# A change to a kernel

A Trainium2 kernel in raw Bass. Each change is traced through the code before it is run; then its result is given, and at the end why.

## The inputs

From the reference program:

~~~python
D_MODEL = 1024
BATCH = 1
SEQ = 512
DEPTH = 1
N_HEADS = 8
HEAD_DIM = 64
ATTN_WIDTH = N_HEADS * HEAD_DIM
MOBA_BLOCK = 256
MOBA_TOPK = 3
Q_CHUNK = 128
POOL_WINDOWS = (2, 4, 8, 16)
N_POOL_GROUPS = len(POOL_WINDOWS)
POOL_WIDTH = D_MODEL // 2
POOL_GROUP_IN = POOL_WIDTH // N_POOL_GROUPS
POOL_GROUP_OUT = D_MODEL // N_POOL_GROUPS
N_BRANCHES = 2
IN_PROJ_WIDTH = 3 * ATTN_WIDTH + POOL_WIDTH + N_BRANCHES * D_MODEL
N_EXPERT_GROUPS = 4
EXPERTS_PER_GROUP = 8
N_EXPERTS = N_EXPERT_GROUPS * EXPERTS_PER_GROUP
TOP_K_INNER = 2
EXPERT_HIDDEN = 256
N_ADA = 6
EPS = 1e-6
kernel_name = "hybrid_moba_pool_hiermoe_adaln"
_drawn_inputs = setup_inputs
def setup_inputs(seed: int = 0) -> dict:
    key = jax.random.key(seed)
    ks = jax.random.split(key, 24)
    f32 = jnp.float32
    L, D = DEPTH, D_MODEL
    def nrm(k, shape, s):
        return jax.random.normal(k, shape, f32) * s
    return {
        "x": nrm(ks[0], (BATCH, SEQ, D), 1.0),
        "c": nrm(ks[1], (BATCH, D), 1.0),
        "w_ada": nrm(ks[2], (L, D, N_ADA * D), 0.5 * D ** -0.5),
        "b_ada": nrm(ks[3], (L, N_ADA * D), 0.01),
        "norm1": 1.0 + nrm(ks[4], (L, D), 0.05),
        "w_in": nrm(ks[5], (L, D, IN_PROJ_WIDTH), D ** -0.5),
        "q_norm": 1.0 + nrm(ks[6], (L, HEAD_DIM), 0.05),
        "k_norm": 1.0 + nrm(ks[7], (L, HEAD_DIM), 0.05),
        "w_attn_up": nrm(ks[8], (L, ATTN_WIDTH, D), ATTN_WIDTH ** -0.5),
        "w_pool": nrm(ks[9], (L, N_POOL_GROUPS, POOL_GROUP_IN, POOL_GROUP_OUT), POOL_GROUP_IN ** -0.5),
        "pool_scale": 1.0 + nrm(ks[10], (L, D), 0.1),
        "w_out": nrm(ks[11], (L, D, D), D ** -0.5),
        "norm2": 1.0 + nrm(ks[12], (L, D), 0.05),
        "w_router_g": nrm(ks[13], (L, D, N_EXPERT_GROUPS), D ** -0.5),
        "b_router_g": nrm(ks[14], (L, N_EXPERT_GROUPS), 0.01),
        "w_router_e": nrm(ks[15], (L, D, N_EXPERTS), D ** -0.5),
        "b_router_e": nrm(ks[16], (L, N_EXPERTS), 0.01),
        "w1": nrm(ks[17], (L, N_EXPERT_GROUPS, EXPERTS_PER_GROUP, D, EXPERT_HIDDEN), D ** -0.5),
        "w3": nrm(ks[18], (L, N_EXPERT_GROUPS, EXPERTS_PER_GROUP, D, EXPERT_HIDDEN), D ** -0.5),
        "w2": nrm(ks[19], (L, N_EXPERT_GROUPS, EXPERTS_PER_GROUP, EXPERT_HIDDEN, D), EXPERT_HIDDEN ** -0.5),
    }
def setup_inputs(seed=0):
    import zlib
    import numpy as np
    out = dict(_drawn_inputs(seed))
    spreads = {}
    factors = {'b_ada': 4.5,
     'norm1': 5.324,
     'q_norm': 8.0,
     'k_norm': 8.0,
     'pool_scale': 3.319,
     'norm2': 3.939,
     'b_router_g': 8.0,
     'b_router_e': 8.0}
    for name, (base, spread) in spreads.items():
        noise = np.random.default_rng([zlib.crc32(name.encode()), seed]).standard_normal(out[name].shape)
        drawn = base * np.exp(spread * noise) if base else spread * noise
        out[name] = __import__('jax').numpy.asarray(drawn.astype(out[name].dtype))
    for name, factor in factors.items():
        out[name] = (out[name] * factor).astype(out[name].dtype)
    return out
~~~

## The kernel

This version passes the check below. Parts that the changes do not touch are left out, as marked.

~~~python
from contextlib import ExitStack
import concourse.bass as bass
from concourse import mybir
F32 = mybir.dt.float32
F32R = mybir.dt.float32r
BF16 = mybir.dt.bfloat16
I32 = mybir.dt.int32
ALU = mybir.AluOpType
ACT = mybir.ActivationFunctionType
AX = mybir.AxisListType
P = 128
T, D = 512, 1024
TT, KT = T // P, D // P
HEADS, HD = 8, 64
AW = HEADS * HD
HP = AW // P
PW = D // 2
WINDOWS = (2, 4, 8, 16)
NG, EPG = 4, 8
E = NG * EPG
F = 256
FT = F // P
SLOTS = 64
PAIRS = E // 2
MAXB = 2 * T // SLOTS
EPS = 1e-6
# ... lines 27 to 32 stand in the diff
def hybrid_trunk(nc, x, c, w_ada, b_ada, norm1, w_in, q_norm, k_norm, w_attn_up, w_pool, pool_scale, w_out,
                 norm2, w_router_g, b_router_g, w_router_e, b_router_e, w1, w3, w2, out):
    x_v = x.rearrange("b (t p) d -> (b t) p d", p=P)
    out_v = out.rearrange("b (t p) d -> (b t) p d", p=P)
    ada_v = w_ada.rearrange("l (p k) n -> (l p) k n", k=KT)
# ... lines 38 to 43 left out
    w2_v = w2.rearrange("l g e (p k) n -> (l g e) p (k n)", k=FT)
    xn2_d = nc.dram_tensor("xn2_scratch", (T, D), F32).ap()
    mod_d = nc.dram_tensor("mod_scratch", (2, D), F32).ap()
    y_d = nc.dram_tensor("y_scratch", (2 * T, D), F32).ap()
    y2_d = nc.dram_tensor("y_overflow", (2 * T, D), F32).ap()
    ctx = ExitStack()
    with ctx:
        def sb(name, shape, dt=F32):
            return ctx.enter_context(nc.sbuf_tensor(name, shape, dt))
        def sem(name):
            return ctx.enter_context(nc.semaphore(name))
        bank = ctx.enter_context(nc.psum_tensor("bank", [P, 8, CH], F32))
        xs = sb("xs", [P, TT, D])
        hT_at = nc.sbuf_base
        hT = sb("hT", [P, KT, T])
        late_at = nc.sbuf_base
        late = sb("late", [P, 2 * 6144])
        g1b = sb("g1b", [P, D])
        g2b = sb("g2b", [P, D])
        arena_at = nc.sbuf_base
        arena = sb("arena", [P, 4 * 6144])
        ROUTE = 3 * TT * E + 4 * E + 2 * TT
        route = sb("route", [P, ROUTE])
        acc = sb("acc", [P, 2, D])
        probs = sb("probs", [P, 2, 2, CH])
        ident = sb("ident", [P, P])
        ones = sb("ones", [P, P])
        identb = sb("identb", [P, P], BF16)
        maskb = sb("maskb", [P, P], BF16)
        lowb = sb("lowb", [P, P], BF16)
        onesb = sb("onesb", [P, P], BF16)
        fold = sb("fold", [P, SLOTS])
        wr = sb("wr", [P, KT, NG + E])
        br = sb("br", [1, NG + E])
        cols = sb("cols", [P, 12, KT])
        ab1 = sb("ab1", [P, 2, KT])
        ab2 = sb("ab2", [P, 2, KT])
        xrel = sb("xrel", [P, 2 * TT])
        xv = sb("xv", [P, 8])
        cth = cols[:, 10, :]
        recip = sb("recip", [P, 16])
        qkg = sb("qkg", [P, 2])
        st = sb("st", [P, 64])
        ss = sb("ss", [P, 2, 2, 8])
        nhalf = sb("nhalf", [P, 8])
        tokc = sb("tokc", [P, TT, 2], BF16)
        tokb = sb("tokb", [P, TT, 2], BF16)
        gidx = sb("gidx", [P, PAIRS], I32)
        sidx = sb("sidx", [P, PAIRS], I32)
        slotv = sb("slotv", [P, PAIRS, 4])
        iotas = sb("iotas", [P, 128])
        xtab = sb("xtab", [P, MAXB + 1], I32)
        cw = sb("cw", [P, 2, TT])
# ... lines 97 to 102 stand in the diff
        wH, wL = wHL[:, 0], wHL[:, 1]
        cH = nc.alloc_sbuf_tensor_at("w_in_chunk_high", [P, KT, CH], F32R, offset=late_at + 4 * 8192)
        cL = nc.alloc_sbuf_tensor_at("w_in_chunk_low", [P, KT, CH], F32R, offset=arena_at + 4 * 14336)
        aH = nc.alloc_sbuf_tensor_at("attn_high", [P, HP, T], F32R, offset=arena_at + 4 * 22528)
        aL = nc.alloc_sbuf_tensor_at("attn_low", [P, HP, T], F32R, offset=arena_at + 4 * 16384)
# ... lines 108 to 112 left out
        oL = nc.alloc_sbuf_tensor_at("w_out_low", [P, 2, KT, CH], F32R, offset=late_at)
        oH0 = nc.alloc_sbuf_tensor_at("w_out_high_0", [P, KT, CH], F32R, offset=arena_at + 4 * 8192)
        oH1a = nc.alloc_sbuf_tensor_at("w_out_high_1a", [P, KT // 2, CH], F32R, offset=arena_at + 4 * 6144)
        oH1b = nc.alloc_sbuf_tensor_at("w_out_high_1b", [P, KT // 2, CH], F32R, offset=arena_at + 4 * 16384)
# ... lines 117 to 120 left out
        def carve(base, start, *shape):
            n = 1
            for s in shape:
                n *= s
            v = base[:, start:start + n]
            names = "abcd"[:len(shape)]
            if len(shape) == 1:
                return v
            return v.rearrange(f"p ({' '.join(names)}) -> p {' '.join(names)}", **dict(zip(names[1:], shape[1:])))
# ... lines 130 to 133 left out
        slot = [carve(AR, 0, 4096), OU[:, 0:4096], OU[:, 4096:8192], carve(AR, 4096, 4096),
                carve(AR, 18432, 4096)]
        qT = carve(AR, 8192, HP, T)
        kT = carve(AR, 10240, HP, T)
        vt = carve(AR, 12288, TT, AW)
        pT = carve(AR, 14336, 4, T)
        attnT = carve(AR, 16384, HP, T)
        sg = carve(AR, 18432, KT, T)
        qn = carve(AR, 22528, 2, AW)
        PT = carve(AR, 22528, 2, 2, TT, P)
# ... lines 144 to 146 left out
        rows = [acc[:, v, 0:CH] for v in range(2)]
# ... lines 148 to 151 left out
        IDX_GROUPS = [range(0, 2), range(2, 4), range(4, PAIRS)]
# ... lines 153 to 156 left out
        PR = probs[:, :, :, :].rearrange("p a b c -> p (a b c)")
        xg = [HT[:, 0:D], HT[:, D:2 * D]]
        xgT = [carve(HT, 3072, KT, P), carve(HT, 2048, KT, P)]
        xg_of = lambda q: PR[:, D:2 * D] if q == 1 else xg[q % 2]
        xgT_of = lambda q: carve(PR, 0, KT, P) if q == 0 else xgT[q % 2]
        place0 = carve(g1b[:, :], 0, TT, 2, SLOTS)
        place = []
        for qs, starts in zip(IDX_GROUPS, ([g1b[:, 512 + 128 * t:] for t in range(TT)],
                                           [HT[:, 128 * t:] for t in range(TT)],
                                           [acc[:, 1, :], HT[:, 3072:], g1b[:, :], PR[:, 0:]])):
            e_ = 2 * len(qs)
            place.append([b[:, 0:e_ * SLOTS // 2].bitcast(BF16).rearrange("p (e s) -> p e s", e=e_) for b in starts])
        c32 = carve(PR, 1024, KT, 32)
        vecs = PR[0:32, 1280:1280 + P]
        halves = xv[:, 6:8]
        mod_rows = route[:, 0:CH]
        mod_cols = cols[:, 10:12, :]
        absb = carve(PR, 0, 2, CH)
        hs = [carve(g1b[:, :], 768, F), carve(g1b[:, :], 512, F)]
        hidT = carve(g1b[:, :], 0, 2, FT, P)
        th = carve(g1b[:, :], 0, 2, FT, SLOTS)
        sl = carve(g1b[:, :], 256, 2, FT, SLOTS)
        hid = carve(g1b[:, :], 512, 2, FT, SLOTS)
        iota_s = iotas[:, 0:SLOTS]
        iota_e = iotas[:, 64:64 + E]
        iota_g = iotas[:, 96:96 + NG]
# ... lines 183 to 189 stand in the diff
        iota_t = HT[:, 0:T]
        sm = ones[:, :]
        cws, toks = sm[:, 0:LAST], sm[:, LAST:2 * LAST]
        cwe, cwr = (sm[:, a:a + TT * 2 * LAST].rearrange("p (t e) -> p t e", t=TT) for a in (4, 20))
        cparts = sm[:, 36:60].bitcast(BF16).rearrange("p (t e c) -> p t e c", t=TT, c=3)
        RT = acc[:, :, :].rearrange("p a b -> p (a b)")
        def worker(base, size):
            used = [0]
            def take(*shape):
# ... lines 199 to 203 left out
                return carve(base, used[0] - n, *shape)
            return take
        work = worker(RT, 2 * D)
        geq, goh, gdif, gexp, gpen = (work(TT, NG) for _ in range(5))
        gbest, gscore, gsum, best1, best2, score1, edif = (work(TT) for _ in range(7))
        em, eq1, maskf, rm = (work(TT, E) for _ in range(4))
        maskm = work(TT * E // 2).bitcast(BF16).rearrange("p (t e) -> p t e", t=TT)
        sums = work(TT * PAIRS * 2).bitcast(BF16).rearrange("p (t q c) -> p t q c", t=TT, q=PAIRS)
        tokg = work(PAIRS)
        work = worker(route[:, :], ROUTE)
        oh1, oh2, rk = (work(TT, E) for _ in range(3))
        cnt = work(E)
# ... lines 216 to 222 stand in the diff
                  ("ada", 2, 1), ("in", 2), ("ada", 3, 0), ("ada", 3, 1), ("in", 3), ("ada", 4, 0), ("in", 6),
                  ("ada", 4, 1), ("in", 7), ("ada", 5, 0), ("in", 4), ("ada", 5, 1), ("in", 5), ("up",),
                  ("out", 0), ("out", 1)]
        SLOT = [0, 1, 2, 3, 0, 1, 2, 4, 0, 2, 4, 1, 0, 0, 1, 1, 0, 0, 1, 1, 0, 1, 2]
        at = {k: n for n, k in enumerate(CHUNKS)}
# ... lines 228 to 255 left out
        hT_act = sem("hT_act")
        ada_used = sem("ada_used")
        ada_rows_done = sem("ada_rows_done")
        ada_rows_out = sem("ada_rows_out")
        ada_cols_done = sem("ada_cols_done")
# ... lines 261 to 268 stand in the diff
        cL_ready = sem("cL_ready")
        hT_used = sem("hT_used")
        hH_ready = sem("hH_ready")
        hL_ready = sem("hL_ready")
        mH_ready = sem("mH_ready")
# ... lines 274 to 308 left out
        exp_out = sem("exp_out")
        mask_ready = sem("mask_ready")
        rank_ready = sem("rank_ready")
        place_ready = sem("place_ready")
        idx_psum = sem("idx_psum")
# ... lines 314 to 320 stand in the diff
        x0_done = sem("x0_done")
        xgT_ready = sem("xgT_ready")
        xgT_act = sem("xgT_act")
        ab_done = sem("ab_done")
        hs_ready = sem("hs_ready")
# ... lines 326 to 329 left out
        y_done = sem("y_done")
# ... lines 331 to 341 left out
        x_zeros = sem("x_zeros")
        y2_zeroed = sem("y2_zeroed")
        x_all_stored = sem("x_all_stored")
        y2_loaded = sem("y2_loaded")
        x_added = sem("x_added")
# ... lines 347 to 355 stand in the diff
        x_rows = sem("x_rows")
        x_rowsT = sem("x_rowsT")
        x_in = sem("x_in")
        x_ab = sem("x_ab")
        x_ab_drained = sem("x_ab_drained")
# ... lines 361 to 371 left out
        def overflow_count(eng):
            eng.wait_ge(xtab_ready, 1)
            return eng.value_load(xtab[0:1, MAXB:MAXB + 1], min_val=0, max_val=MAXB)
        def overflow_blocks(eng, n, body, before=None, after=None):
# ... lines 376 to 382 left out
        def all_pairs(step, before_last=None, near_end=None):
            for q in range(PAIRS):
                if q == PAIRS - RING // 2 and before_last:
# ... lines 386 to 393 left out
        side_no = {k: n for n, k in enumerate(SIDE)}
# ... lines 395 to 406 left out
        def _(sp):
            sp.dma_start(cols[:, C_, :], c.rearrange("b (p k) -> (b p) k", k=KT)).then_inc(c_loaded, 16)
            for n, k in enumerate(CHUNKS):
                if n == 1:
                    for t in range(TT):
                        sp.dma_start(xs[:, t, :], x_v[t]).then_inc(x_loaded[t], 16)
                if n >= 4:
# ... lines 414 to 417 left out
                    elif old[0] == "in":
                        units = 4 * (IN.index(old) + 1)
                        if units <= U_K:
                            sp.wait_ge(unit_done, units)
                        elif units <= U_P:
                            sp.wait_ge(cL_ready, KT * IN.index(old))
                        else:
                            sp.wait_ge(wL_ready, units - U_P)
                    elif old in ADA_NOW:
                        sp.wait_ge(ada_rows_done, ADA_NOW.index(old) + 1)
                    else:
                        sp.wait_ge(ada_used, ADA.index(old) + 1)
                if k == ("out", 1):
                    sp.wait_ge(side_done, len(SIDE))
                if k[0] == "ada":
                    src = ada_v[:, 4 * k[2]:4 * k[2] + 4, D * k[1]:D * (k[1] + 1)]
                    dst = slot[SLOT[n]].rearrange("p (k n) -> p k n", k=4)
                    if k == ADA_NOW[-1]:
                        sp.dma_start(dst[:, 0:2], src[:, 0:2]).then_inc(first_half_loaded, 16)
                        dst, src = dst[:, 2:4], src[:, 2:4]
                elif k[0] == "in":
                    src = win_v[:, :, CH * k[1]:CH * (k[1] + 1)]
                    dst = slot[SLOT[n]].rearrange("p (k n) -> p k n", k=KT)
                elif k[0] == "up":
                    src = wup_v
                    dst = slot[SLOT[n]].rearrange("p (k n) -> p k n", k=HP)
                else:
                    src = wout_v[:, :, CH * k[1]:CH * (k[1] + 1)]
                    dst = slot[SLOT[n]].rearrange("p (k n) -> p k n", k=KT)
                sp.dma_start(dst, src).then_inc(slot_loaded[SLOT[n]], 16)
            sp.wait_ge(side_drained, len(SIDE))
            def load13(e, s):
                sp.dma_start(w13[s][:, 0].rearrange("p k f -> p (k f)"), w1_v[e]).then_inc(w13_loaded[s], 16)
                sp.dma_start(w13[s][:, 1].rearrange("p k f -> p (k f)"), w3_v[e]).then_inc(w13_loaded[s], 16)
            def load13_half(e, s, half):
                n = KT * F // 2
                for w, src in enumerate((w1_v, w3_v)):
# ... lines 455 to 503 stand in the diff
            def rows_of(table, done):
                for t in range(TT):
                    sp.dma_start(yg[:, t], table[2 * P * t:2 * P * (t + 1), :].rearrange("(p j) d -> p j d", j=2)
                                 ).then_inc(done[t], 16)
            def overflow_zeros():
                sp.wait_ge(x_zeros, 1)
                sp.dma_start(y2_d.rearrange("(p n) d -> p n d", p=P),
                             ysb[1].unsqueeze(1).broadcast_to([P, 2 * T // P, D])).then_inc(y2_zeroed, 16)
            def overflow_rows():
                sp.wait_ge(x_all_stored, 1)
                for t in range(TT):
                    sp.dma_start(yg[:, t], y2_d[2 * P * t:2 * P * (t + 1), :].rearrange("(p j) d -> p j d", j=2)
                                 ).then_inc(y2_loaded, 16)
                sp.wait_ge(x_added, TT)
            for i in range(3):
                sp.wait_ge(y_stored[i], 16 * len(range(i, STORED, 3)))
            rows_of(y_d, yg_loaded)
            n_over = overflow_count(sp)
            sp.wait_ge(y_done, PAIRS)
            overflow_blocks(sp, n_over, overflow, overflow_zeros, overflow_rows)
            for n in range(2 * TT):
                t, w = n % TT, slice(CH * (n // TT), CH * (n // TT + 1))
                sp.wait_ge(out_ready, n + 1)
                sp.dma_start(out_v[t][:, w], xs[:, t, w]).then_inc(out_stored, 16)
            sp.wait_ge(out_stored, 16 * 2 * TT)
        @block.tensor
        def _(pe):
# ... lines 531 to 618 left out
            def side(*k):
# ... lines 620 to 627 left out
                if k[0] in ("g1", "g2"):
                    pe.wait_ge(ada_used, 2 if k[0] == "g1" else 8)
                    last = mm(bank[:, b, :], ones[:, :], acc[:, k[0] == "g2", CH * k[1]:CH * (k[1] + 1)],
# ... lines 631 to 638 left out
                elif k[0] == "cols":
                    v = k[1]
                    pe.wait_ge(ada_used, 4 if v else 6)
                    for h in range(2):
                        r = 64 * v + 32 * h
                        last = mm(bank[r:r + 32, b, :], ones[:, 0:32], acc[:, v, CH * h:CH * (h + 1)],
# ... lines 645 to 656 left out
            def ada_rows(v, part_half):
                n = 2 * v + part_half
                w = slot[n].rearrange("p (k n) -> p k n", k=4)
                for kk in range(4):
# ... lines 661 to 665 left out
                    for h in range(2):
                        r = 64 * h + 32 * (k % 2)
                        last = mm(bank[r:r + 32, 7, :], c32[:, k, :], w[:, kk, CH * h:CH * (h + 1)],
# ... lines 669 to 676 left out
            def keep_warm(count, b, first=0, n=CH):
# ... lines 678 to 747 left out
            def router(t):
# ... lines 749 to 751 left out
                for k in range(KT):
                    mm(o, h2T[:, t % 2, k, :], wr[:, k, :], start=k == 0, stop=False)
# ... lines 754 to 801 left out
            def slot_sums(g, pairs=None):
                pe.wait_ge(place_ready, g + 1)
                for q in pairs or IDX_GROUPS[g]:
                    for t in range(TT):
                        e = 2 * (q - IDX_GROUPS[g][0])
# ... lines 807 to 809 left out
                    if q >= STORED:
                        i = q - STORED
                        for t in range(TT):
                            e = 2 * (q - IDX_GROUPS[g][0])
# ... lines 814 to 817 left out
                if q == IDX_GROUPS[g][-1]:
                    last.then_inc(idx_psum, 1)
# ... lines 820 to 835 left out
            def gate_up(q):
                slots = [(2 * q + x) % RING for x in range(2)]
                if q in (RING // 2, RING // 2 + 1):
                    pe.wait_ge(w13_first[q - RING // 2], 64)
                for s in slots:
                    pe.wait_ge(w13_loaded[s], 32 * (2 * q // RING + 1))
# ... lines 842 to 846 left out
                for k in range(KT):
# ... lines 848 to 852 left out
                    for x, s in enumerate(slots):
# ... lines 854 to 862 left out
                    if q == 1 and k >= KT - 3:
                        n = 4 * (k - KT + 3)
                        slot_sums(2, IDX_GROUPS[2][n:n + 4])
                    if q >= 1 and k == (KT - 1 if q == 1 else 3):
                        hidden_transposes(q - 1)
                last.then_inc(ab_done, 1)
            def hidden_transposes(q):
                pe.wait_ge(hs_ready, q + 1)
                if q >= 2:
                    pe.wait_ge(hid_ready, q - 1)
                for ft in range(FT):
                    last = nc.tensor.transpose(bank[:, 4 + q % 2, P * ft:P * (ft + 1)], hs[q % 2][:, ft:F:FT],
# ... lines 875 to 894 stand in the diff
            def step(q):
                gate_up(q)
                if 1 <= q < PAIRS - 1:
                    gather_transposes(q + 1)
                if q >= 1:
                    down(q - 1)
            def spread(q, n):
                i, t, w = q - STORED, n % TT, slice(CH * (n // TT), CH * (n // TT + 1))
# ... lines 903 to 913 left out
            all_pairs(step, near_end=lambda: counts.append(overflow_count(pe)))
# ... lines 915 to 926 left out
            def overflow(b):
# ... lines 928 to 948 left out
                for w in range(2):
                    for ft in range(FT):
                        last = mm(bank[:, 4, SLOTS * (2 * w + ft):SLOTS * (2 * w + ft + 1)],
                                  absb[:, 0, F * w + ft:F * (w + 1):FT], fold[:, :], start=True, stop=True)
                last.then_inc(x_st, 1)
                pe.wait_ge(x_hid, b + 1)
# ... lines 955 to 961 stand in the diff
        def _(act):
            sc = nc.scalar
            act.dma_start(vecs[0:KT, :], norm1.rearrange("b (k p) -> (b k) p", p=P)).then_inc(small_loaded, 16)
            act.dma_start(vecs[KT:32, :], b_ada.rearrange("l (k p) -> (l k) p", p=P)[0:32 - KT]).then_inc(small_loaded, 16)
            act.dma_start(cols[:, N2, :], norm2.rearrange("b (p k) -> (b p) k", k=KT)).then_inc(small_loaded, 16)
# ... lines 967 to 1019 left out
            for u in range(UNITS):
# ... lines 1021 to 1048 left out
                if u == 0:
                    act.dma_start(g1b[:, :], b_ada[0, 2 * D:3 * D].partition_broadcast(P)).then_inc(g_bias_loaded, 16)
                    act.dma_start(g2b[:, :], b_ada[0, 5 * D:6 * D].partition_broadcast(P)).then_inc(g_bias_loaded, 16)
# ... lines 1052 to 1121 left out
            def modulate_gathered(q):
                if q >= 1:
                    act.wait_ge(xt_ready, q + 1)
                if q >= 2:
                    act.wait_ge(ab_done, q - 1)
# ... lines 1127 to 1135 left out
            def hidden_tanh(q):
                act.wait_ge(ab_done, q + 1)
# ... lines 1138 to 1140 left out
            def hidden_copy(q):
                act.wait_ge(hT_done, q + 1)
                if q >= 2:
                    act.wait_ge(y_done, q - 1)
                sc.copy(hidT[:, q % 2].rearrange("p f s -> p (f s)"),
                        bank[:, 4 + q % 2, 0:FT * P]).then_inc(hid_ready, 1)
# ... lines 1147 to 1154 left out
            def y_high(i, h):
                w = slice(CH * h, CH * (h + 1))
# ... lines 1157 to 1159 left out
            def near_end():
                counts.append(overflow_count(act))
# ... lines 1162 to 1170 left out
            def overflow(b):
# ... lines 1172 to 1174 left out
                sc.activation(th[:, 0].rearrange("p f s -> p (f s)"), bank[:, 4, 0:FT * SLOTS],
# ... lines 1176 to 1178 left out
        def _(dve):
# ... lines 1180 to 1208 left out
            v.memset(PR[:, 1024:1280], 0.0)
# ... lines 1210 to 1217 left out
            v.tensor_scalar(st[:, 4:8], st[:, 0:4], 1.0 / D, EPS, ALU.mult, ALU.add).then_inc(x_var, 1)
# ... lines 1219 to 1223 left out
            def norm_cols(src, nrow, dst, jb_scale, jb_shift, done):
                link(v.tensor_tensor(dst[:, 1, :], src[:, 8:16], cols[:, BA + jb_shift, :], ALU.add))
                link(v.tensor_tensor(dst[:, 0, :], src[:, 0:8], cols[:, BA + jb_scale, :], ALU.add))
                v.scalar_tensor_tensor(out=dst[:, 0, :], in0=dst[:, 0, :], scalar=1.0, in1=cols[:, nrow, :],
# ... lines 1228 to 1246 left out
            def chunk_low(i, ks):
                w = slot[slot_of(IN[i])].rearrange("p (k n) -> p k n", k=KT)
                for k in ks:
                    dve.wait_ge(cH_ready, KT * (i - 1) + k + 1)
                    v.tensor_tensor(cL[:, k, :], w[:, k, :], cH[:, k, :].bitcast(F32),
                                    ALU.subtract).then_inc(cL_ready, 1)
            def weights_low(u):
                dve.wait_ge(wH_ready, u - U_P + 1)
                v.tensor_tensor(wL[:, u % 2], unit_weights(u), wH[:, u % 2].bitcast(F32),
                                ALU.subtract).then_inc(wL_ready, 1)
# ... lines 1257 to 1273 left out
            def qk_gain(u):
                dve.wait_ge(qkT_ready, u + 1)
                dst = (qT if u < 4 else kT)[:, :, P * (u % 4):P * (u % 4 + 1)]
                g = qkg[:, 0:1] if u < 4 else qkg[:, 1:2]
                v.tensor_scalar(dst, bank[:, 4 + u % 2, :].rearrange("p (j q) -> p j q", j=HP), g, None,
# ... lines 1279 to 1295 left out
            def side(*k):
# ... lines 1297 to 1299 left out
                if k[0] in ("g1", "g2"):
                    g = (g1b if k[0] == "g1" else g2b)[:, CH * k[1]:CH * (k[1] + 1)]
                    dve.wait_ge(g_bias_loaded, 32)
                    v.tensor_tensor(g, bank[:, b, :], g, ALU.add).then_inc(side_drained, 1)
                elif k[0] == "cols":
                    r = slice(64 * k[1], 64 * (k[1] + 1))
                    v.tensor_copy(mod_rows[r], bank[r, b, :]).then_inc(side_drained, 1)
# ... lines 1307 to 1323 left out
            def rows_low(ks):
                for k in ks:
# ... lines 1326 to 1330 left out
                    v.tensor_tensor(hL[:, k, :], hT[:, k, :], hH[:, k, :].bitcast(F32),
                                    ALU.subtract).then_inc(hL_ready, 1)
# ... lines 1333 to 1336 left out
            for u in range(UNITS):
# ... lines 1338 to 1354 left out
                    qk_scale(u)
                if u in (0, 1):
                    chunk_low(1, range(4 * u, 4 * u + 4))
                if u in (7, 9):
                    side("g1", u // 2 - 3)
# ... lines 1360 to 1366 stand in the diff
                if u == U_GA + 2:
                    side("cols", 0)
                if u in (28, 30):
                    side("g2", (u - 28) // 2)
                if U_P <= u + 1 < UNITS:
# ... lines 1372 to 1376 left out
            def out_weights_low(h, ks):
                w = slot[slot_of(("out", h))].rearrange("p (k n) -> p k n", k=KT)
                for k in ks:
                    dve.wait_ge(oH_ready, KT * h + k + 1)
                    v.tensor_tensor(oL[:, h, k, :], w[:, k, :], w_out_high(h, k).bitcast(F32),
                                    ALU.subtract).then_inc(oL_ready, 1)
            def merged_low(m):
                dve.wait_ge(mH_ready, m + 1)
                v.tensor_tensor(mL[:, m, :], mergedT[:, m, :], mH[:, m, :].bitcast(F32),
                                ALU.subtract).then_inc(mL_ready, 1)
# ... lines 1387 to 1392 left out
            def residual(t, h):
                n = t + TT * h
                dve.wait_ge(yo_done, n + 1)
                w = slice(CH * h, CH * (h + 1))
# ... lines 1397 to 1412 left out
            for t in range(TT + 1):
# ... lines 1414 to 1417 left out
                if t < TT:
                    dve.wait_ge(x_sq, TT + t + 1)
                    v.tensor_scalar(st[:, 40 + t:41 + t], st[:, 8 + t:9 + t], 1.0 / D, EPS, ALU.mult,
# ... lines 1421 to 1428 left out
            S4, S32 = [P, TT, NG], [P, TT, E]
            lg = bank[:, 6, 0:TT * 36].rearrange("p (t n) -> p t n", t=TT)
            gl, el = lg[:, :, 0:NG], lg[:, :, NG:NG + E]
# ... lines 1432 to 1438 left out
            v.tensor_tensor(gdif, gl, bc(gbest, S4, 2), ALU.subtract).then_inc(exp_in, 1)
# ... lines 1440 to 1445 left out
            first_max(em, best1, E, iota_e, S32, eq1, score1, oh1)
# ... lines 1447 to 1449 left out
            first_max(em, best2, E, iota_e, S32, eq1, score1, oh2)
            v.tensor_tensor(maskm, oh1, oh2, ALU.add).then_inc(mask_ready, 1)
            v.tensor_tensor(edif, best2, best1, ALU.subtract).then_inc(exp_in, 1)
# ... lines 1453 to 1456 left out
            ranks = bank[:, 7, 0:TT * E].rearrange("p (t e) -> p t e", t=TT)
            link(v.scalar_tensor_tensor(out=rm.rearrange("p t e -> p (t e)"), in0=bank[:, 7, 0:TT * E],
# ... lines 1459 to 1463 left out
            def one_hot(g, ts):
                qs = IDX_GROUPS[g]
# ... lines 1466 to 1471 left out
            def indices(g):
                a, b = IDX_GROUPS[g][0], IDX_GROUPS[g][-1] + 1
                dve.wait_ge(idx_psum, g + 1)
                link(v.tensor_copy(slotv[:, a:b, :], idx_bank(g)[:, 4 * a:4 * b].rearrange("p (q c) -> p q c", c=4)))
                v.scalar_tensor_tensor(out=gidx[:, a:b], in0=slotv[:, a:b, 0], scalar=float(OUT_OF_BOUNDS),
                                       in1=slotv[:, a:b, 1], op0=ALU.add, op1=ALU.add).then_inc(idx_ready, 1)
                link(v.scalar_tensor_tensor(out=tokg[:, a:b], in0=slotv[:, a:b, 0], scalar=float(OUT_OF_BOUNDS),
# ... lines 1479 to 1483 left out
                if g < len(IDX_GROUPS) - 1:
                    last.then_inc(sidx_ready, 1)
            def weights_of_last():
                es, S = slice(2 * STORED, E), [P, TT, 2 * LAST]
# ... lines 1488 to 1490 left out
                for c in range(3):
                    link(v.tensor_copy(cparts[:, :, :, c], cwe))
                    if c < 2:
                        link(v.tensor_tensor(cwe, cwe, cparts[:, :, :, c], ALU.subtract))
# ... lines 1495 to 1506 left out
            def modulate_gathered(q):
                if q >= 1:
                    dve.wait_ge(xt_ready, q + 1)
                if q >= 2:
                    dve.wait_ge(ab_done, q - 1)
# ... lines 1512 to 1526 left out
            def drain_y(q):
                dve.wait_ge(y_done, q + 1)
                if q >= 3:
                    dve.wait_ge(y_stored[q % 3], 16 * (q // 3))
                for h in range(2):
                    w = slice(CH * h, CH * (h + 1))
                    last = v.tensor_tensor(ysb[q % 3][:, w], bank[:, 6 + h, :], g2b[:, w], ALU.mult)
                last.then_inc(y_drained, 1)
            def drain_last(i, halves_=range(2)):
                q = STORED + i
                dve.wait_ge(y_stored[q % 3], 16 * (q // 3))
                for h in halves_:
                    w = slice(CH * h, CH * (h + 1))
                    if q == PAIRS - 1 and h == 0:
                        dve.wait_ge(y_half, 1)
                    else:
                        dve.wait_ge(y_done, q + 1)
# ... lines 1544 to 1549 left out
            def y_low(i, h):
                w = slice(CH * h, CH * (h + 1))
                dve.wait_ge(yH_ready, 2 * i + h + 1)
                last = v.tensor_tensor(yHL[:, i, 1, w], ysb[(STORED + i) % 3][:, w], yHL[:, i, 0, w].bitcast(F32),
                                       ALU.subtract)
# ... lines 1555 to 1563 left out
            def near_end():
                counts.append(overflow_count(dve))
# ... lines 1566 to 1599 left out
            dve.wait_ge(ab_done, 1)
            one_hot(2, range(3, TT))
            def overflow_counts():
                link(v.tensor_scalar(nx[0], cnt, float(SLOTS), None, ALU.is_gt))
                for m in range(2, T // SLOTS):
                    link(v.scalar_tensor_tensor(out=nx[0], in0=cnt, scalar=float(SLOTS * m), in1=nx[0],
# ... lines 1606 to 1608 left out
                while s < E:
                    nxt = 3 - cur
                    v.tensor_copy(nx[nxt][:, 0:s], nx[cur][:, 0:s])
                    link(v.tensor_tensor(nx[nxt][:, s:E], nx[cur][:, s:E], nx[cur][:, 0:E - s], ALU.add))
                    cur, s = nxt, 2 * s
                incl = nx[cur]
                for h in range(2):
                    half = incl[:, E // 2 * h:E // 2 * (h + 1)]
                    S = [P, E // 2, MAXB]
                    link(v.tensor_tensor(xcmp, bc(half, S, 2), iota_b.unsqueeze(1).broadcast_to(S), ALU.is_le))
                    link(v.tensor_reduce(xsum[:, h, :], xcmp.rearrange("p e b -> p b e"), AX.X, ALU.add))
                link(v.tensor_tensor(xsum[:, 0, :], xsum[:, 0, :], xsum[:, 1, :], ALU.add))
                link(v.tensor_scalar(xsum[:, 0, :], xsum[:, 0, :], float(E - 1), None, ALU.min))
                v.tensor_copy(xtab[:, 0:MAXB], xsum[:, 0, :])
                link(v.tensor_copy(xtab[:, MAXB:MAXB + 1], incl[:, E - 1:E]))
                v.tensor_scalar(xbase[:, :], cnt[:, 0:1], 0.0, float(E * SLOTS - 1), ALU.mult,
                                ALU.add).then_inc(xtab_ready, 1)
                dve.wait_ge(xtab_ready, 1)
                link(v.tensor_tensor(cnt, incl, nx[0], ALU.subtract))
                link(v.tensor_scalar(cnt, cnt, float(SLOTS), float((E - 1) * SLOTS), ALU.mult, ALU.add))
                link(v.tensor_scalar(nx[cur], iota_e, -float(SLOTS), float(E * SLOTS), ALU.mult, ALU.add))
                e64 = nx[cur]
                link(v.tensor_tensor(cnt, cnt, e64, ALU.subtract))
                link(v.tensor_scalar(xem, rk, float(SLOTS), None, ALU.is_ge))
# ... lines 1633 to 1635 left out
                for j, oh in enumerate((oh1, oh2)):
# ... lines 1637 to 1643 left out
            for n in range(2 * TT):
                t, w = n % TT, slice(CH * (n // TT), CH * (n // TT + 1))
                if n < TT:
                    dve.wait_ge(yg_loaded[t], 16)
                    add_stored(t)
                dve.wait_ge(spread_done, n + 1)
# ... lines 1650 to 1677 stand in the diff
                    last = v.tensor_scalar(xgT[0][:, k, 0:SLOTS], bank[:, k // 4, P * (k % 4):P * (k % 4) + SLOTS],
                                           ab2[:, 0, k:k + 1], ab2[:, 1, k:k + 1], ALU.mult, ALU.add)
                last.then_inc(x_in, 1)
                dve.wait_ge(x_th, b + 1)
                v.scalar_tensor_tensor(out=sl[:, 0].rearrange("p f s -> p (f s)"),
                                       in0=th[:, 0].rearrange("p f s -> p (f s)"), scalar=1.0,
                                       in1=bank[:, 4, 0:FT * SLOTS], op0=ALU.add, op1=ALU.mult).then_inc(x_silu, 1)
                dve.wait_ge(x_silu, b + 1)
                v.scalar_tensor_tensor(out=hid[:, 0].rearrange("p f s -> p (f s)"),
                                       in0=sl[:, 0].rearrange("p f s -> p (f s)"), scalar=0.5,
                                       in1=bank[:, 4, FT * SLOTS:2 * FT * SLOTS], op0=ALU.mult,
                                       op1=ALU.mult).then_inc(x_hid, 1)
                dve.wait_ge(x_y, b + 1)
                for h in range(2):
                    w = slice(CH * h, CH * (h + 1))
# ... lines 1693 to 1697 left out
            def overflow_rows():
                dve.wait_ge(out_ready, 2 * TT)
                dve.wait_ge(y2_loaded, 16 * TT)
                for t in range(TT):
                    add_stored(t)
                    v.tensor_copy(xv[:, 7:8], xbase[:, :]).then_inc(x_added, 1)
            overflow_blocks(dve, counts[0], overflow, overflow_zeros, overflow_rows)
        @block.gpsimd
        def _(pool):
# ... lines 1707 to 1723 left out
            for h in range(2):
                for i in range(2):
                    link(g.memset(halves[64 * i:64 * (i + 1), h:h + 1], float(h == i)))
# ... lines 1727 to 1744 left out
            g.iota(iota_e, pattern=[[-1, E]], base=E, **kw)
            g.iota(iota_b, pattern=[[1, MAXB]], base=0, **kw)
# ... lines 1747 to 1755 left out
            pool.dma_start(wr[:, :, 0:NG], w_router_g.rearrange("l (p k) n -> (l p) k n", k=KT)).then_inc(late_loaded, 16)
            pool.dma_start(wr[:, :, NG:NG + E], w_router_e.rearrange("l (p k) n -> (l p) k n", k=KT)).then_inc(late_loaded, 16)
            pool.dma_start(br[:, 0:NG], b_router_g).then_inc(late_loaded, 16)
            pool.dma_start(br[:, NG:NG + E], b_router_e).then_inc(late_loaded, 16)
# ... lines 1760 to 1766 left out
            for gi, w in enumerate(WINDOWS):
                pool.wait_ge(unit_drained_act, U_P - U_V + gi + 1)
                src, s, b = pT[:, gi, :], 1, 0
                while s < w:
                    dst = ptmp[b]
                    g.tensor_copy(dst[:, 0:s], src[:, 0:s])
                    link(g.tensor_tensor(dst[:, s:T], src[:, s:T], src[:, 0:T - s], ALU.add))
                    src, s, b = dst, 2 * s, 1 - b
                g.tensor_tensor(src[:, 0:w - 1], src[:, 0:w - 1], recip[:, 0:w - 1], ALU.mult)
                link(g.tensor_scalar(src[:, w - 1:T], src[:, w - 1:T], 1.0 / w, None, ALU.mult))
                g.tensor_tensor(pT[:, gi, :], src, pT[:, gi, :], ALU.subtract).then_inc(pooled, 1)
                pool.wait_ge(pooled, gi + 1)
            link(g.memset(zeros, 0.0))
# ... lines 1780 to 1788 stand in the diff
                                ALU.subtract).then_inc(aL_ready, 1)
            wu = slot[slot_of(("up",))].rearrange("p (k n) -> p k n", k=HP)
            for m in range(KT):
                uH, uL = up_parts(m)
                pool.wait_ge(aH_ready, HP + m + 1)
                g.tensor_tensor(uL, wu[:, :, P * m:P * (m + 1)], uH.bitcast(F32),
                                ALU.subtract).then_inc(aL_ready, 1)
# ... lines 1796 to 1799 left out
            def gather(dst, ix, done):
                pool.indirect_dma_start(out=dst, out_offset=None, in_=xn2_d,
# ... lines 1802 to 1807 left out
            for q in range(1, STORED + 5):
                if q >= 5:
                    if q == 5:
                        pool.wait_ge(sidx_ready, len(IDX_GROUPS))
# ... lines 1812 to 1814 left out
                if q < PAIRS:
                    for g_, qs in enumerate(IDX_GROUPS):
# ... lines 1817 to 1838 left out
            overflow_blocks(pool, overflow_count(pool), overflow, overflow_zeros, overflow_rows)
_INS = ['x', 'c', 'w_ada', 'b_ada', 'norm1', 'w_in', 'q_norm', 'k_norm', 'w_attn_up', 'w_pool', 'pool_scale',
        'w_out', 'norm2', 'w_router_g', 'b_router_g', 'w_router_e', 'b_router_e', 'w1', 'w3', 'w2']
def kernel(**inputs):
    import numpy as _np
# ... lines 1844 to 1850 stand in the diff
        arrays[f"in_{name}_dram"] = a
        args.append(nc.dram_tensor(f"in_{name}_dram", a.shape, _mybir.dt.from_np(a.dtype), kind="ExternalInput").ap())
    args.append(nc.dram_tensor("out_0_dram", (1, T, D), F32, kind="ExternalOutput").ap())
    hybrid_trunk(nc, *args)
    r = _run(nc, [arrays], core_ids=[0])
    return r.results[0]["out_0_dram"]
~~~

## The check

Each version is built for the chip and then run in the instruction-level simulator with its race detector on. The run must end, and the outputs must be finite and agree with the reference within bounds. A version can fail by a data race, a semaphore race, a deadlock, NaN or inf, wrong values, a read of memory that it has not written, or a refusal by the build. The simulator fills memory that was never written with NaN and refuses most reads of bytes that still belong to an earlier tile. The race detector takes semaphore waits and drains, with what follows from them, as order. Queue order serves between TensorE's matmuls and transposes, except in the row-tile case below; on another engine it does not order a compute instruction's write after an earlier compute instruction's read, whatever the distance. It also counts as data races, when nothing orders them, two engines on one PSUM bank and 32-partition quadrant, reads included; two matmuls from different row tiles of one tiling mode into one bank and quadrant; and two Pool instructions in which different Q7 cores both read or both write the same 16 partitions, the cores being counted from each operand's start partition. A wait on an engine's compute instruction covers its earlier compute instructions. Most reads of SBUF or PSUM bytes last written under another tensor's name are refused, padding included.

## Change 1, to the kernel above

~~~diff
--- before.py
+++ after.py
@@ -27,6 +27,7 @@
 NEG = -1e30
 CH = 512
 RING = 6
+RING2 = 8
 OUT_OF_BOUNDS = 4096
 LAST = 2
 STORED = PAIRS - LAST
@@ -97,6 +98,7 @@
         xbase = sb("xbase", [P, 1])
         gidxx = sb("gidxx", [P, 1], I32)
         sidxx = sb("sidxx", [P, 1], I32)
+        extra = sb("extra", [P, 3 * D])
         hL = nc.alloc_sbuf_tensor_at("hT_low", [P, KT, T], F32R, offset=hT_at)
         hH = nc.alloc_sbuf_tensor_at("hT_high", [P, KT, T], F32R, offset=arena_at + 4 * 4096)
         wHL = nc.alloc_sbuf_tensor_at("w_in_parts", [P, 2, 2, KT, P], F32R, offset=late_at + 4 * 4096)
@@ -183,7 +185,9 @@
         iota_b = iotas[:, 100:100 + MAXB]
         ring = [AR[:, 6144 * s:6144 * (s + 1)] for s in range(4)] + [late[:, 0:6144], late[:, 6144:12288]]
         w13 = [carve(r, 2048 if s == 1 else 0, 2, KT, F) for s, r in enumerate(ring)]
-        w2s = [carve(r, 0 if s == 1 else 4096, FT, D) for s, r in enumerate(ring)]
+        w2s = [[r[:, a + D * ft:a + D * (ft + 1)] for ft in range(FT)]
+               for r, a in [(r, 0 if s == 1 else 4096) for s, r in enumerate(ring)] + [(extra, 0)]]
+        w2s.append([extra[:, 2 * D:3 * D], PR[:, 0:D]])
         yg = carve(AR, 12288, TT, 2, D)
         yHL = nc.alloc_sbuf_tensor_at("y_parts", [P, LAST, 2, D], F32R, offset=arena_at + 4 * 20480)
         spreadT = nc.alloc_sbuf_tensor_at("slot_to_token", [P, LAST, TT, P], F32R, offset=hT_at + 4 * 1024)
@@ -216,7 +220,7 @@
         nx = [work(E) for _ in range(3)]
         xsum = st[:, 0:2 * MAXB].rearrange("p (h b) -> p h b", h=2)
         posf = work(2, TT)
-        xcmp = carve(PR, 0, E // 2, MAXB)
+        xcmp = carve(wr[:, :, :].rearrange("p k n -> p (k n)"), 0, E // 2, MAXB)
         xem = wr[:, :, :].rearrange("p k n -> p (k n)")[:, 0:TT * E].rearrange("p (t e) -> p t e", t=TT)
         ysb = [carve(PR, 1024, D), carve(RT, 0, D), carve(RT, D, D)]
         CHUNKS = [("ada", 1, 0), ("ada", 1, 1), ("ada", 0, 0), ("ada", 0, 1), ("in", 0), ("in", 1), ("ada", 2, 0),
@@ -261,8 +265,7 @@
         ab1_ready = sem("ab1_ready")
         vecs_ready = sem("vecs_ready")
         first_half_loaded = sem("first_half_loaded")
-        mod_cols_moved = sem("mod_cols_moved")
-        mod_stored = sem("mod_stored")
+        mod_moved = sem("mod_moved")
         ab2_ready = sem("ab2_ready")
         cH_used = sem("cH_used")
         cH_ready = sem("cH_ready")
@@ -314,7 +317,7 @@
         idx_ready = sem("idx_ready")
         w13_loaded = [sem(f"w13_loaded{i}") for i in range(RING)]
         w13_first = [sem(f"w13_first{i}") for i in range(2)]
-        w2_loaded = [sem(f"w2_loaded{i}") for i in range(RING)]
+        w2_loaded = [sem(f"w2_loaded{i}") for i in range(RING2)]
         xg_loaded = [sem(f"xg_loaded{i}") for i in range(2)]
         xt_ready = sem("xt_ready")
         place0_ready = sem("place0_ready")
@@ -347,9 +350,7 @@
         xtab_ready = sem("xtab_ready")
         x_loaded_w = sem("x_loaded_w")
         x_turns = sem("x_turns")
-        x_rel = sem("x_rel")
         x_steps = sem("x_steps")
-        x_base = sem("x_base")
         x_place = sem("x_place")
         x_idx_psum = sem("x_idx_psum")
         x_idx = sem("x_idx")
@@ -455,49 +456,61 @@
                     dst = w13[s][:, w].rearrange("p k f -> p (k f)")[:, n * half:n * (half + 1)]
                     sp.dma_start(dst, src[e][:, n * half:n * (half + 1)]).then_inc(
                         w13_loaded[s] if half else w13_first[s // 2], 16)
-            def load2(e, s):
-                sp.dma_start(w2s[s].rearrange("p k n -> p (k n)"), w2_v[e]).then_inc(w2_loaded[s], 16)
+            def load2(e, fts=range(FT)):
+                s = e % RING2
+                if s < RING2 - 1:
+                    if s < RING:
+                        dst = ring[s][:, 0:2 * D] if s == 1 else ring[s][:, 4096:4096 + 2 * D]
+                    else:
+                        dst = extra[:, 0:2 * D]
+                    sp.dma_start(dst, w2_v[e]).then_inc(w2_loaded[s], 16)
+                else:
+                    for ft in fts:
+                        sp.dma_start(w2s[s][ft], w2_v[e][:, D * ft:D * (ft + 1)]).then_inc(w2_loaded[s], 16)
             def load_pair(e):
-                if e + 2 < E:
-                    sp.wait_ge(ab_done, e // 2 + 2 - RING // 2)
-                    for j in range(2, 4):
-                        load13(e + j, (e + j) % RING)
+                sp.wait_ge(ab_done, e // 2 + 1 - RING // 2)
+                for j in range(2):
+                    load13(e + j, (e + j) % RING)
                 load2_pair(e)
             def load2_pair(e):
-                sp.wait_ge(y_done, e // 2 + 1 - RING // 2)
+                sp.wait_ge(y_done, e // 2 + 1 - RING2 // 2)
                 for j in range(2):
-                    load2(e + j, (e + j) % RING)
+                    load2(e + j)
             load13(0, 0)
-            load2(0, 0)
+            load2(0)
             load13(3, 3)
-            load2(3, 3)
+            load2(3)
             sp.wait_ge(yo_done, TT)
             load13(1, 1)
             load13(4, 4)
+            load2(6)
+            load2(7, range(1))
             for t in range(TT):
                 if t == TT - 1:
                     sp.wait_ge(yo_done, 2 * TT)
-                    load2(1, 1)
+                    load2(1)
                 sp.wait_ge(xn2_ready, t + 1)
                 sp.dma_start(xn2_d[P * t:P * (t + 1), :], xn2[:, t, :]).then_inc(xn2_stored, 16)
             load13(2, 2)
-            load2(2, 2)
-            load2(4, 4)
+            load2(2)
+            load2(4)
             load13(5, 5)
-            load2(5, 5)
+            load2(5)
             for q in range(2):
                 for half in range(2):
                     sp.wait_ge(*((ab_done, q + 1) if half else (ab_half, q + 1)))
                     for s in (2 * q, 2 * q + 1):
                         load13_half(RING + s, s, half)
-            load2_pair(RING)
-            for e in range(RING + 2, E, 2):
+            sp.wait_ge(idx_psum, len(IDX_GROUPS))
+            load2(7, range(1, FT))
+            load2_pair(RING2)
+            for e in range(RING + 4, E, 2):
                 load_pair(e)
             def overflow(b):
                 e = sp.value_load(xtab[0:1, bass.ds(b, 1)], min_val=0, max_val=E - 1)
                 for src, dst in ((w1_v, w13[0][:, 0].rearrange("p k f -> p (k f)")),
                                  (w3_v, w13[0][:, 1].rearrange("p k f -> p (k f)")),
-                                 (w2_v, w2s[0].rearrange("p k n -> p (k n)"))):
+                                 (w2_v, ring[0][:, 4096:4096 + 2 * D])):
                     sp.dma_start(dst, src[bass.ds(e, 1)].rearrange("o p n -> (o p) n")).then_inc(x_loaded_w, 16)
                 sp.wait_ge(x_y, b + 1)
                 sp.sem_inc(x_turns, 1)
@@ -875,20 +888,20 @@
                                                ident[:, :])
                 last.then_inc(hT_done, 1)
             def down(q):
-                slots = [(2 * q + x) % RING for x in range(2)]
                 pe.wait_ge(hid_ready, q + 1)
                 if q == 0:
                     pe.wait_ge(sidx_ready, len(IDX_GROUPS))
-                for s in slots:
-                    pe.wait_ge(w2_loaded[s], 16 * (2 * q // RING + 1))
+                slots2 = [(2 * q + x) % RING2 for x in range(2)]
+                for s in slots2:
+                    pe.wait_ge(w2_loaded[s], (16 if s < RING2 - 1 else 32) * (2 * q // RING2 + 1))
                 if q >= 1:
                     pe.wait_ge(y_drained, q)
                 for h in range(2):
                     for ft in range(FT):
-                        for x, s in enumerate(slots):
+                        for x, s in enumerate(slots2):
                             last = mm(bank[SLOTS * x:SLOTS * (x + 1), 6 + h, :],
                                       hidT[:, q % 2, ft, SLOTS * x:SLOTS * (x + 1)],
-                                      w2s[s][:, ft, CH * h:CH * (h + 1)], start=ft == 0, stop=ft == FT - 1)
+                                      w2s[s][ft][:, CH * h:CH * (h + 1)], start=ft == 0, stop=ft == FT - 1)
                     if h == 0 and q == PAIRS - 1:
                         last.then_inc(y_half, 1)
                 last.then_inc(y_done, 1)
@@ -955,7 +968,7 @@
                 for ft in range(FT):
                     for h in range(2):
                         last = mm(bank[0:SLOTS, 6 + h, :], hid[:, 0, ft, :],
-                                  w2s[0][:, ft, CH * h:CH * (h + 1)], start=ft == 0, stop=ft == FT - 1)
+                                  w2s[0][ft][:, CH * h:CH * (h + 1)], start=ft == 0, stop=ft == FT - 1)
                 last.then_inc(x_y, 1)
             overflow_blocks(pe, counts[0], overflow)
         @block.scalar
@@ -1360,7 +1373,7 @@
                 if u == 12:
                     side("cols", 1)
                 if u == UNITS - 1:
-                    dve.wait_ge(mod_cols_moved, 16)
+                    dve.wait_ge(mod_moved, 32)
                     norm_cols(mod_cols.rearrange("p v k -> p (v k)"), N2, ab2, 4, 3, ab2_ready)
                 if U_GP + 2 <= u <= U_GA + 1:
                     side("B", u - 2 - U_GP)
@@ -1650,28 +1663,28 @@
                 v.tensor_tensor(xs[:, t, w], bank[:, n, :], xs[:, t, w], ALU.add).then_inc(out_ready, 1)
             def overflow(b):
                 v.tensor_scalar(xrel[:, :], posf.rearrange("p j t -> p (j t)"), xbase[:, :], None,
-                                ALU.subtract).then_inc(x_rel, 1)
-                dve.wait_ge(x_rel, b + 1)
+                                ALU.subtract).then_inc(x_steps, 1)
+                dve.wait_ge(x_steps, 8 * b + 1)
                 v.tensor_tensor(xplace, bc(xrel[:, :], [P, 2 * TT, SLOTS], 2),
                                 iota_s.unsqueeze(1).broadcast_to([P, 2 * TT, SLOTS]), ALU.is_equal).then_inc(x_place, 1)
-                v.tensor_scalar(xbase[:, :], xbase[:, :], float(SLOTS), None, ALU.add).then_inc(x_base, 1)
-                dve.wait_ge(x_base, b + 1)
+                v.tensor_scalar(xbase[:, :], xbase[:, :], float(SLOTS), None, ALU.add).then_inc(x_steps, 1)
+                dve.wait_ge(x_steps, 8 * b + 2)
                 dve.wait_ge(x_idx_psum, b + 1)
                 r = slice(0, SLOTS)
                 v.tensor_copy(xv[r, 0:3], bank[r, 0, 0:3]).then_inc(x_steps, 1)
-                dve.wait_ge(x_steps, 6 * b + 1)
+                dve.wait_ge(x_steps, 8 * b + 3)
                 v.tensor_tensor(xv[r, 3:4], xv[r, 0:1], xv[r, 1:2], ALU.add).then_inc(x_steps, 1)
-                dve.wait_ge(x_steps, 6 * b + 2)
+                dve.wait_ge(x_steps, 8 * b + 4)
                 v.tensor_scalar(xv[r, 4:5], xv[r, 3:4], 0.0, float(OUT_OF_BOUNDS), ALU.is_equal,
                                 ALU.mult).then_inc(x_steps, 1)
-                dve.wait_ge(x_steps, 6 * b + 3)
+                dve.wait_ge(x_steps, 8 * b + 5)
                 v.scalar_tensor_tensor(out=xv[r, 5:6], in0=xv[r, 4:5], scalar=-1.0, in1=xv[r, 3:4], op0=ALU.add,
                                        op1=ALU.add).then_inc(x_steps, 1)
-                dve.wait_ge(x_steps, 6 * b + 4)
+                dve.wait_ge(x_steps, 8 * b + 6)
                 v.tensor_copy(gidxx[r, :], xv[r, 5:6]).then_inc(x_steps, 1)
                 v.scalar_tensor_tensor(out=sidxx[r, :], in0=xv[r, 5:6], scalar=2.0, in1=xv[r, 2:3], op0=ALU.mult,
                                        op1=ALU.add).then_inc(x_steps, 1)
-                dve.wait_ge(x_steps, 6 * b + 6)
+                dve.wait_ge(x_steps, 8 * b + 8)
                 v.tensor_copy(xv[r, 6:7], xv[r, 5:6]).then_inc(x_idx, 1)
                 dve.wait_ge(x_rowsT, b + 1)
                 for k in range(KT):
@@ -1780,9 +1793,9 @@
             pool.dma_start(y_d.rearrange("(p n) (h d) -> p (n h) d", p=P, h=2),
                            zeros.unsqueeze(1).broadcast_to([P, 4 * T // P, CH])).then_inc(y_zeroed, 16)
             pool.wait_ge(side_drained, side_no[("cols", 0)] + 1)
-            pool.dma_start(mod_d.rearrange("v (h n) -> (v h) n", h=2), mod_rows[0:P:32, :]).then_inc(mod_stored, 16)
-            pool.wait_ge(mod_stored, 16)
-            pool.dma_start(mod_cols, mod_d.rearrange("v (p k) -> p v k", k=KT)).then_inc(mod_cols_moved, 16)
+            pool.dma_start(mod_d.rearrange("v (h n) -> (v h) n", h=2), mod_rows[0:P:32, :]).then_inc(mod_moved, 16)
+            pool.wait_ge(mod_moved, 16)
+            pool.dma_start(mod_cols, mod_d.rearrange("v (p k) -> p v k", k=KT)).then_inc(mod_moved, 16)
             for kk in range(HP):
                 pool.wait_ge(aH_ready, kk + 1)
                 g.tensor_tensor(aL[:, kk, :], attnT[:, kk, :], aH[:, kk, :].bitcast(F32),
@@ -1844,7 +1857,8 @@
     import concourse.bacc as _bacc
     from concourse import mybir as _mybir
     from concourse.bass_utils import run_bass_kernel_spmd as _run
-    nc = _bacc.Bacc("TRN2", target_bir_lowering=False, num_devices=1)
+    nc = _bacc.Bacc("TRN2", target_bir_lowering=False, num_devices=1,
+                     dynamic_dma_scratch_size=4096)
     arrays, args = {}, []
     for name in _INS:
         a = _np.ascontiguousarray(inputs[name])
~~~

### Trace

1. The hunks, in order.
 - `RING2 = 8` is a new constant.
 - `extra` is a new SBUF tensor, [P, 3072] F32.
 - `w2s` becomes a list of per-`ft` slices. Slots 0 to 5 lie in the ring, slot 6 in `extra[:, 0:2D]`, and slot 7 in `extra[:, 2D:3D]` and `PR[:, 0:D]`.
 - `xcmp` moves from `PR` to `wr`.
 - `mod_cols_moved` and `mod_stored` become `mod_moved`.
 - `w2_loaded` grows from 6 to 8.
 - `x_rel` and `x_base` fold into `x_steps`.
 - The SP loaders `load2`, `load_pair` and `load2_pair`, and their order, are rewritten; a wait on `idx_psum` is added; the overflow destination is respelled.
 - `down` and the PE overflow index `w2s[s][ft]`.
 - DVE waits on `mod_moved` at 32, and on `x_steps` with eight steps a block.
 - Pool's two mod DMAs use `mod_moved`.
 - `dynamic_dma_scratch_size=4096` is given.

2. Does the space still fit? Bytes per partition: `xs` and `hT` 32768, `late` 49152, `g1b` and `g2b` 8192, `arena` 98304: 188416. `route` is 520 floats, 2080: 190496. `acc` and `probs` 16384: 206880. `ident` and `ones` 1024, four bf16 squares 1024, `fold` 256, `wr` 1152, `br` 144: 210480. `cols` 384, `ab1` and `ab2` 128, `xrel` and `xv` 64, `recip` 64, `qkg` 8, `st` 256, `ss` 128, `nhalf` 32: 211544. `tokc` and `tokb` 32, `gidx` and `sidx` 128, `slotv` 256, `iotas` 512, `xtab` 68, `cw` 32, three one-word tensors 12: 212584. `extra` adds 12288: 224872. The Trainium skill's SBUF page gives 224 KiB active, 229376, less the SWDGE descriptor scratch, 16 KiB by default. With the scratch at 4096 the limit is about 225,100, leaving a little over 200 bytes. Before, about 212,800 less 212584 left about the same. Rounding each small tensor up to 32 bytes adds 184 and still fits.

3. Can Pool's DMAs live in a scratch a quarter as large? The largest printed one is `y_zeroed`: 128 x 16 = 2048 runs of 2 KiB, so 128 per SDMA engine plus a completion. The skill's DMA page gives 16-byte descriptors and tx and rx rings on separate groups of 16 partitions, so 4096 bytes hold at most 256 per engine. The `wr` loads have 1024 runs, 64 per engine. Each fits alone. Queued together, the printed late loads and `y_zeroed` come to slightly over 256; the Trainium skill does not say how a full ring waits, and some Pool DMAs are left out. This stays a small doubt with no fault shown.

4. Do the new `w2s` slices hold what `down` expects? The old form was `carve(r, start, FT, D)`; `[:, ft, CH*h:...]` is float start + 1024·ft + 512·h. The new `r[:, a+D*ft:a+D*(ft+1)]` followed by `CH*h` is the same float. `load2` writes `w2_v[e]`, 2048 floats, in one run for slots 0 to 6, with start 0 for slots 1 and 6 and 4096 otherwise, as in `w2s`. Slot 7 gets two [P, 1024] halves, each to its own slice. `PR` is assigned above `w2s`. The operands stay F32 in SBUF at the same partitions, legal for TensorE.

5. Is each `w2` expert loaded once, in time? Experts 0, 3, 6, half of 7, 1, 2, 4, 5 are issued first, then the rest of 7. `load2_pair(8)` issues 8 and 9, and `range(10, 32, 2)` issues 10 to 31. Waits: e=8 has `y_done` 4+1-4 = 1, so pair 0 has left slots 0 and 1. e=14 has 4, so pair 3 has left slots 6 and 7. e=30 has 12, so pair 11 (22, 23; slots 6, 7) is finished. No slot is overwritten early.

6. Are the semaphore counts right? In `down(3)`, 6//8+1 = 1: slot 6 waits 16 and slot 7 waits 32, met only by both halves. In `down(4)` slots 0 and 1 wait 32. In `down(15)`, 30//8+1 = 4: 64 and 128. A next-round increment comes only after the `y_done` that follows PE's wait on the previous round, so no other increment can meet an old wait.

7. Does `w13` still cover every expert? 0 to 5 come first; `load13_half` gives 6, 7, 8, 9; `load_pair` starts at 10. e=10 waits `ab_done` 5+1-3 = 3, so pair 2 (slots 4, 5) is finished. e=30 waits 13, so pair 12 (24, 25; slots 0, 1) is finished. The previous loop reached the same values with its e+2 offset.

8. Can SP block itself? `wait_ge(idx_psum, 3)` needs `slot_sums(2, ...)` in `gate_up(1)` at k=7, whose list `[8:12]` ends at pair 15. That needs `place_ready` 3 and the first loads, all issued earlier. `load2_pair(8)` needs `down(0)`, which uses w2 slots 0 and 1, also issued. `down(3)` needs slot 7's second half, issued before that wait. No cycle is found.

9. Who else uses `PR[0:1024]`, the riskiest new home? `xgT_of(0)` fills all of it and `gate_up(0)` reads it. `place[2][3]` takes 24·32 = 768 floats, written by DVE after `ab_done` 1 and read by `slot_sums(2)`. Does `ab_done` 2 suffice? No: its `last` is the k=7 gate matmul, issued before those final sums. The added `sp.wait_ge(idx_psum, len(IDX_GROUPS))` follows them. `last.then_inc(idx_psum, 1)` sits after the q loop; if the q >= STORED reads reassign `last`, as in the sums, they are covered. Those lines are left out. The Trainium skill says matmuls complete in program order, so PE's earlier reads are covered too. Writers DVE and ACT reach SP through PE.

10. And after that? `xg_of(1)` and `ysb[0]` begin at float 1024. `xcmp` has left. `absb` is an overflow buffer, filled from PE's overflow products, issued after `down(15)`. `absb` therefore follows slot 7's last reader. `PR` is a view of `probs`, so the name stays one.

11. Is `wr` free for `xcmp`? It needs 16·16 = 256 floats of 288. The router's matmuls end before the logits in bank 6 that DVE has read by then. `xem` takes `wr[0:128]` later in the same function; `link` around the `xcmp` reduction and the later `xsum` steps separates them. That closes.

12. Do the late overlays still wait for the ring? `yg` covers arena floats 12288 to 20480 and `yHL` 20480 to 24576, slots 2 and 3. Their last w2 users are experts 26 and 27 under modulus 8, again pair 13, the same as under 6. `y_stored` for pairs up to 13 follows `down(13)`. Pairs 14 and 15 use slots 4 to 7, outside both overlays.

13. `x_steps`: subtraction 1, `xbase` 2, copy 3, then 4, 5, 6, `gidxx` 7, `sidxx` 8. The waits 8b+1 to 8b+6 and 8b+8 match, with b=1 starting at 9. Only DVE increments it in printed code. The wait at 8b+2 also covers the `xplace` read of `xrel`.

14. `mod_moved`: the store gives 16, Pool waits 16, then the load gives 32, and DVE waits 32. Both are full counts and the second DMA is issued after the first landed. Semaphores: +2, -1, -2, one fewer in all.

15. Weighing. No fault is shown. The riskiest access is the DMA of expert 7's second half into `PR[:, 0:D]`, closed by the `idx_psum` wait, with the unseen `last` lines and the smaller scratch as remaining doubts; a race there would come first if either failed. The version is expected to pass.

Verdict before the run: it passes the check (chance of passing: 85 in 100).

### Result

The version passed the check. It also gave the right result on a Trainium2 chip.

## Why change 1 passed

A near version failed with a data race:

~~~text
RaceCondition: Single-core race (core 0)
WRITE(probs) without proper synchronization with prior op READ(probs) which is PE instruction #1582, but this WRITE is only synchronized with PE instructions through #1578. The current op is SDMA packets on HWDGE queue of SP (qSPDynamicHW) engines 0,1,2,3,4,5,6,7,8,9,10,11,12,13,14,15 (#69 on engine 0).
Prior Instruction I-2252 :  PE Matmult out=[dt.float32@bank_set+3824:[[4096, 128], [1, 4]]] in=[dt.bfloat16@acc_set+1608:[[4096, 128], [1, 4]], dt.bfloat16@probs_set+1024:[[4096, 128], [1, 128]]] start_tensor_calc=False stop_tensor_calc=True tile_size=(128, 128) tile_position=(0, 0) 
[cut]
~~~

From that version to this one:

~~~diff
--- before.py
+++ after.py
@@ -502,4 +502,5 @@
                     for s in (2 * q, 2 * q + 1):
                         load13_half(RING + s, s, half)
+            sp.wait_ge(idx_psum, len(IDX_GROUPS))
             load2(7, range(1, FT))
             load2_pair(RING2)
~~~

The riskiest new access is the load of expert 7's second half: `w2s.append([extra[:, 2 * D:3 * D], PR[:, 0:D]])` sends it to the start of `PR`. `place[2]` for the last token tile also lives there (768 floats), and PE reads it in `slot_sums(2, ...)`.

The last earlier wait on SP is `ab_done` 2. That increment is attached to the last gate matmul of `gate_up(1)`, but the call for pairs 12 to 15 is issued after that matmul, inside the k = 7 trip. A wait on an instruction covers only what precedes it, so those reads need another wait, here `sp.wait_ge(idx_psum, len(IDX_GROUPS))`, whose increment follows the last pair's sums.

The near version differs by that one line. Its message names a WRITE of `probs` from SP against PE read #1582, ordered only through #1578. #1578 is likely the `ab_done` matmul. The offset, taken as 1024 bf16 elements, is 16 experts of 64 slots, which is pair 12. The fourth matmul after #1578 is then its token tile 3, the tile kept in `PR`. The deciding rule is in the message and the check's statement of semaphore order; the placement comes from the code.

The trace in hindsight. The forecast was right. Step 9 decided it: it asked whether `ab_done` 2 suffices, answered no because the k = 7 gate matmul precedes the final sums, and closed the question with the `idx_psum` wait. The near version's race is that case. 

Recounted and holding: 224872 of about 225,100 bytes, the `y_done` waits 1, 4 and 12, the `w2_loaded` counts 64 and 128, and eight `x_steps` a block.

Step 9 left open the unprinted sums for pairs from `STORED` on, and step 3 the smaller scratch with unseen Pool DMAs. The pass and the chip run settle both for this program. Steps 10 and 11 also lean partly on left-out lines.

To carry over. When a DMA is given a buffer that TensorE still reads, find the last matmul that reads it and check that the semaphore waited on is incremented by that matmul or by a later compute instruction or explicit drain of TensorE, or by something that follows such a drain or a wait on one of these; an increment on another matmul of the same loop trip may come earlier.
